# A change to a kernel

A Trainium2 kernel in Tile for eight cores. Each change is traced through the code before it is run; then its result is given, and at the end why.

## The inputs

From the reference program:

~~~python
D_MODEL = 1024
BATCH = 1
SEQ = 1024
DEPTH = 1
DEC_BATCH = 1
DEC_SEQ = 1024
PAST_LEN = 128
GRID_W = 64
N_ATTN_HEADS = 8
ATTN_HEAD_DIM = 64
D_ATTN = N_ATTN_HEADS * ATTN_HEAD_DIM
WIN_ROWS_MAX = 8
WIN_COLS = 16
D_SSD = D_MODEL
SSD_HEAD_DIM = 64
N_SSD_HEADS = D_SSD // SSD_HEAD_DIM
SSD_GROUPS = 2
SSD_HEADS_PER_GROUP = N_SSD_HEADS // SSD_GROUPS
SSD_STATE = 128
SSD_CONV_W = 5
SSD_CHUNK = 128
D_XBC = D_SSD + 2 * SSD_GROUPS * SSD_STATE
DT_MIN = 1e-3
DT_MAX = 1e-1
D_MIX = D_ATTN + D_SSD
D_IN = 3 * D_ATTN + D_SSD + D_XBC + 2 * N_SSD_HEADS
D_FF = 2816
FFN_CONV_W = 3
EPS = 1e-6
kernel_name = 'hybrid_natten_ssd_encoder'
_drawn_inputs = setup_float32
def setup_float32(seed: int = 0) -> dict:
    key = jax.random.key(0)
    ks = jax.random.split(key, 24)
    f32 = jnp.float32
    def nrm(k, shape, scale):
        return jax.random.normal(k, shape, f32) * scale
    def gain(k, shape):
        return 1.0 + 0.05 * jax.random.normal(k, shape, f32)
    dt0 = jnp.exp(jax.random.uniform(ks[12], (DEPTH, 2, N_SSD_HEADS), f32, math.log(DT_MIN), math.log(DT_MAX)))
    return {
        'x_prompt': nrm(ks[0], (BATCH, SEQ, D_MODEL), 1.0),
        'x_sample': nrm(ks[1], (DEC_BATCH, DEC_SEQ, D_MODEL), 1.0),
        'norm_mix_pre': gain(ks[2], (DEPTH, D_MODEL)),
        'norm_mix_post': gain(ks[3], (DEPTH, D_MODEL)),
        'w_in': nrm(ks[4], (DEPTH, D_MODEL, D_IN), D_MODEL ** -0.5),
        'attn_rpb': nrm(ks[5], (DEPTH, N_ATTN_HEADS, 2 * WIN_ROWS_MAX - 1, 2 * WIN_COLS - 1), 0.02),
        'attn_out_norm': gain(ks[6], (DEPTH, D_ATTN)),
        'ssd_conv_w': nrm(ks[7], (DEPTH, SSD_CONV_W, D_XBC), SSD_CONV_W ** -0.5),
        'ssd_conv_b': nrm(ks[8], (DEPTH, D_XBC), 0.02),
        'ssd_dt_bias': dt0 + jnp.log(-jnp.expm1(-dt0)),
        'ssd_a_log': jnp.log(jax.random.uniform(ks[9], (DEPTH, 2, N_SSD_HEADS), f32, 1.0, 16.0)),
        'ssd_d': gain(ks[10], (DEPTH, N_SSD_HEADS)),
        'ssd_norm': gain(ks[11], (DEPTH, D_SSD)),
        'w_out': nrm(ks[13], (DEPTH, D_MIX, D_MODEL), D_MIX ** -0.5),
        'norm_ffn_pre': gain(ks[14], (DEPTH, D_MODEL)),
        'norm_ffn_post': gain(ks[15], (DEPTH, D_MODEL)),
        'w_gate': nrm(ks[16], (DEPTH, D_MODEL, D_FF), D_MODEL ** -0.5),
        'w_up': nrm(ks[17], (DEPTH, D_MODEL, D_FF), D_MODEL ** -0.5),
        'ffn_conv_w': nrm(ks[18], (DEPTH, FFN_CONV_W, D_FF), FFN_CONV_W ** -0.5),
        'ffn_conv_b': nrm(ks[19], (DEPTH, D_FF), 0.02),
        'w_down': nrm(ks[20], (DEPTH, D_FF, D_MODEL), D_FF ** -0.5),
    }
def setup_float32(seed=0):
    import zlib
    import numpy as np
    out = dict(_drawn_inputs(seed))
    spreads = {}
    factors = {'attn_rpb': 6.246, 'ssd_d': 3.333, 'ffn_conv_b': 5.063, 'ssd_conv_b': 3.192}
    for name, (base, spread) in spreads.items():
        noise = np.random.default_rng([zlib.crc32(name.encode()), seed]).standard_normal(out[name].shape)
        drawn = base * np.exp(spread * noise) if base else spread * noise
        out[name] = __import__('jax').numpy.asarray(drawn.astype(out[name].dtype))
    for name, factor in factors.items():
        out[name] = (out[name] * factor).astype(out[name].dtype)
    return out
def setup_inputs():
    return {k: jnp.asarray(v).astype(jnp.bfloat16) for k, v in setup_float32(0).items()}
~~~

## The kernel

This version passes the check below.

~~~python
import numpy as np
import ml_dtypes
import concourse.bass as bass
from concourse import mybir
from concourse.kernels.custom_comms.operand import DstId, remote_transfer
from concourse.kernels.custom_comms.subchip_allgather import plan
from concourse.libnrt import PhysicalAddress
BF = mybir.dt.bfloat16
F32 = mybir.dt.float32
AF = mybir.ActivationFunctionType
ALU = mybir.AluOpType
AX = mybir.AxisListType
SYNC = mybir.DependencyInfo(mybir.DependencyClass.Sync, mybir.DependencyReason.DATA)
NOSYNC = mybir.DependencyInfo(mybir.DependencyClass.NoSync, mybir.DependencyReason.DATA)
EPS = 1e-6
SEQ = 1024
DM = 1024
DFF = 2816
NF = DFF // 128
NEG = -30000.0
C_Q, C_K, C_V, C_DT, C_X, C_Z = 0, 128, 256, 384, 392, 776
NW = 1032
def input_shard_spec():
    return {}
def _const_bf():
    p = np.arange(128)
    q = p % 64
    start = np.clip(q - 8, 0, 48)
    kc = np.arange(64)
    inside = (kc[None, :] >= start[:, None]) & (kc[None, :] < start[:, None] + 16)
    cmask = np.where(inside, 0.0, NEG).astype(np.float32)
    return cmask.astype(ml_dtypes.bfloat16)
def _const_f32():
    p = np.arange(128)
    tu = (p[:, None] <= p[None, :]).astype(np.float32)
    tl = (p[:, None] >= p[None, :]).astype(np.float32)
    ones = np.ones((128, 128), np.float32)
    k = np.arange(128)
    m24 = ((k[:, None] < 24) & (k[:, None] % 8 == np.arange(8)[None, :])).astype(np.float32)
    half = np.full((128, 1), -0.5, np.float32)
    return np.concatenate([tu, tl, ones, m24, half], axis=1)
def _const_rows():
    out = np.zeros((96, 8, 1024), np.float32)
    for k in range(24):
        out[k, k % 8, :] = -1.0
    pair = (np.arange(1024) % 128) // 2
    for i in range(64):
        out[24 + i, 0:4, :] = np.where(pair < i, NEG, 0.0)
        out[24 + i, 4:8, :] = np.where(pair > i, NEG, 0.0)
    return out.astype(ml_dtypes.bfloat16)
def _const_l():
    out = np.zeros((128, 1024), np.float32)
    out[0:24] = 1.0
    pair = (np.arange(1024) % 128) // 2
    for i in range(64):
        out[56 + i] = pair == i
    return out.astype(ml_dtypes.bfloat16)
def _const_edge():
    m = np.ones((8, 4), np.float32)
    m[0, 0] = m[0, 2] = 0.0
    m[7, 1] = m[7, 3] = 0.0
    return m
def kernel(tc, ins, outs):
    nc = tc.nc
    V, S, G, T = nc.vector, nc.scalar, nc.gpsimd, nc.tensor
    groups = [list(range(8))]
    pid = nc.partition_id()
    quarter = pid % 4
    grp = quarter // 2
    par = pid % 2
    cbf_d = nc.inline_tensor(_const_bf(), name="cbf")
    cf_d = nc.inline_tensor(_const_f32(), name="cf32")
    crow_d = nc.inline_tensor(_const_rows(), name="crow")
    lrow_d = nc.inline_tensor(_const_l(), name="lrow")
    cedge_d = nc.inline_tensor(_const_edge(), name="cedge")
    toep_d = nc.dram_tensor("toep", [64, 30 * 127], BF)
    def w2(name):
        return ins[name][0]
    def chain(prev, cur):
        if prev is not None:
            tc.add_manual_dep(cur.ins, prev.ins.name, NOSYNC, reason="bank order")
        return cur
    with (
        tc.tile_pool(name="persist", bufs=1) as pp,
        tc.tile_pool(name="psum", bufs=2, space=bass.MemoryType.PSUM) as psp,
    ):
        def ps(tag, shape, dt=F32):
            return psp.tile(shape, dt, name="ps_" + tag, tag=tag)
        def exchange(dst, src, **how):
            with tc.collective(replica_groups=groups, shared_outs=[dst], sems=1) as cc:
                inc = cc.remote_dma_broadcast_einops(dst, src, remote_sem=cc.sems[0], **how)
                cc.wait_inc(cc.sems[0], inc, acquire=[dst])
        ident = pp.tile([128, 128], BF, name="ident")[:]
        ones = pp.tile([128, 128], BF, name="ones")[:]
        cmask = pp.tile([128, 64], BF, name="cmask")[:]
        cf = pp.tile([128, 393], F32, name="cf_s")
        tu, tl, onesf, m24 = cf[:, 0:128], cf[:, 128:256], cf[:, 256:384], cf[:, 384:392]
        wout = pp.tile([128, 12, 1024], BF, name="wout", tag="wo")
        vecs = pp.tile([128, 64], F32, name="vecs")
        gb = pp.tile([128, 16], BF, name="gb")
        vecf = pp.tile([128, 88], F32, name="vecf")
        gpost = pp.tile([128, 1024], BF, name="gpost")
        xT = pp.tile([128, 8, 2, 130], BF, name="xT")
        RA = pp.tile([128, 8, 130], BF, name="RA")
        RS = pp.tile([128, 8, 260], BF, name="RS")
        MS = pp.tile([128, 8, 2, 130], BF, name="MS")
        sqa = pp.tile([128, 2, 4, 130], BF, name="sqa")
        epst = pp.tile([128, 1], F32, name="epst")
        nhalf = pp.tile([128, 1], F32, name="nhalf")
        V.memset(nhalf[:], -0.5)
        V.memset(epst[:], EPS)
        poolX = tc.tile_pool(name="xbuf", bufs=1, side="right")
        px = poolX.__enter__()
        poolA = tc.tile_pool(name="mixA", bufs=1, side="right")
        pa = poolA.__enter__()
        poolB = tc.tile_pool(name="mixB", bufs=1)
        pb = poolB.__enter__()
        xs_t = px.tile([128, 8, 1024], BF, name="xs_t", tag="xs")
        W = pa.tile([128, 8, NW], BF, name="W")
        hT = pa.tile([128, 8, 1024], BF, name="hT")
        raw = pa.tile([128, 3, 1028], BF, name="raw")
        rows0 = pb.tile([8, 128], BF, name="rows0")
        def vec_rows(name):
            return ins[name][0].rearrange("(r p) -> r p", p=128)
        G.dma_start(out=rows0[:], in_=vec_rows("norm_mix_pre"))
        win = w2("w_in").rearrange("(k p) c -> p k c", p=128)
        G.dma_start(out=W[:, :, 0:128], in_=win[:, :, bass.ds(quarter * 128, 128)])
        G.memset(ident, 1.0)
        G.affine_select(out=ident, in_=ident, pattern=[[1, 128]], compare_op=ALU.is_equal, fill=0.0,
                        base=0, channel_multiplier=-1)
        S.preload_act_table_set("natural_log_exp_and_others")
        V.memset(ones, 1.0)
        def load_w(c0, n, off):
            nc.sync.dma_start(out=W[:, :, c0:c0 + n], in_=win[:, :, off])
        with tc.If(pid < 4) as cmp:
            for t in range(8):
                nc.sync.dma_start(out=xs_t[:, t, :], in_=ins["x_prompt"][0, t * 128:(t + 1) * 128, :])
        with cmp.Else():
            for t in range(8):
                nc.sync.dma_start(out=xs_t[:, t, :], in_=ins["x_sample"][0, t * 128:(t + 1) * 128, :])
        load_w(C_K, 128, bass.ds(quarter * 128 + 512, 128))
        load_w(C_V, 128, bass.ds(quarter * 128 + 1024, 128))
        load_w(C_DT, 4, bass.ds(quarter * 4 + 4096, 4))
        load_w(C_DT + 4, 4, bass.ds(quarter * 4 + 4112, 4))
        dtp_raw = pb.tile([128, 2, 2, 4], BF, name="dtp_raw")
        nc.sync.dma_start(out=dtp_raw[:, 0], in_=w2("ssd_dt_bias")[:, bass.ds(quarter * 4, 4)].partition_broadcast(128))
        nc.sync.dma_start(out=dtp_raw[:, 1], in_=w2("ssd_a_log")[:, bass.ds(quarter * 4, 4)].partition_broadcast(128))
        nc.sync.dma_start(out=cf[:], in_=cf_d[:, :])
        load_w(C_X + 256, 128, bass.ds(grp * 128 + par * 256 + 3584, 128))
        load_w(C_X, 256, bass.ds(quarter * 256 + 2560, 256))
        rows2 = pb.tile([88, 128], BF, name="rows2")
        rpbs = pb.tile([30, 127], BF, name="rpbs")
        V.memset(rpbs[:], 0.0)
        G.dma_start(out=rpbs[:, 48:79], in_=w2("attn_rpb").rearrange("h a b -> (h a) b")[bass.ds(quarter * 30, 30), :])
        G.dma_start(out=cmask, in_=cbf_d[:, :])
        G.dma_start(out=toep_d[:, :].rearrange("q (r c) -> r q c", r=30),
                    in_=rpbs[:].unsqueeze(1).to_broadcast([30, 64, 127]))
        rows1 = pb.tile([64, 128], BF, name="rows1")
        V.memset(rows1[:], 0.0)
        def rowload(dst, r0, n, src):
            G.dma_start(out=dst[r0:r0 + n, :], in_=src)
        cwv, cbv = w2("ssd_conv_w"), ins["ssd_conv_b"][0]
        offs = [quarter * 256, quarter * 256 + 128, grp * 128 + par * 256 + 1024]
        for i, o in enumerate(offs):
            rowload(rows1, 8 + 5 * i, 5, cwv[:, bass.ds(o, 128)])
            rowload(rows1, 28 + i, 1, cbv[bass.ds(o, 128)].unsqueeze(0))
        rowload(rows1, 32, 4, vec_rows("attn_out_norm"))
        rowload(rows1, 36, 8, vec_rows("ssd_norm"))
        rowload(rows1, 44, 8, vec_rows("norm_mix_post"))
        rowload(rows1, 52, 8, vec_rows("norm_ffn_pre"))
        bias = pb.tile([128, 15, 64], BF, name="bias")
        for h in range(2):
            src = bass.AP(toep_d, 63 + h * 15 * 127, [[30 * 127 - 1, 64], [127, 15], [1, 64]])
            G.dma_start(out=bias[64 * h:64 * h + 64, :, :], in_=src)
        load_w(C_Z, 256, bass.ds(quarter * 256 + 1536, 256))
        dsk = pb.tile([128, 2], BF, name="dsk")
        dvec = ins["ssd_d"][0]
        for h in range(2):
            src = dvec[bass.ds(quarter * 4, 4)].rearrange("(a b) -> b a", b=2)[h:h + 1, :]
            nc.sync.dma_start(out=dsk[64 * h:64 * h + 64, :], in_=src.partition_broadcast(64).squeeze(1))
        L = pb.tile([128, 1024], BF, name="L")
        qblk_t = pp.tile([128, 2, 8, 130], BF, name="qblk", tag="sq")
        qblk = qblk_t[:].rearrange("p a b c -> p (a b c)")[:, 0:2048].rearrange("p (r q) -> p r q", r=16)
        xtp = pb.tile([128, 8, 2, 384], BF, name="xtp")
        MA = pb.tile([128, 8, 130], BF, name="MA")
        V.memset(qblk, 0.0)
        for c in range(3):
            G.memset(raw[:, c, 0:2], 0.0)
            G.memset(raw[:, c, 1026:1028], 0.0)
        G.memset(xtp[:], 0.0)
        for t in (MA, MS):
            G.memset(t[:], 0.0)
        xres = pb.tile([128, 2, 1024], BF, name="xres")
        xh = pb.tile([4, 1024], BF, name="xh")
        edge = pb.tile([4, 1], F32, name="edge")
        fcw = w2("ffn_conv_w").rearrange("t (f p) -> t f p", p=128)
        for t in range(3):
            rowload(rows2, 22 * t, 22, fcw[t])
        rowload(rows2, 66, 22, vec_rows("ffn_conv_b"))
        g8 = pb.tile([128, 8], F32, name="g8")
        pg8 = ps("o", [128, 8], BF)
        ss = pb.tile([128, 8], F32, name="ss")
        zs = pb.tile([128, 2, 1024], BF, name="zs")
        rstd = pb.tile([128, 8], F32, name="rstd")
        def scale_w(c0, c1, after=None):
            for k in range(8):
                chain(after, V.tensor_scalar(out=W[:, k, c0:c1], in0=W[:, k, c0:c1], scalar1=g8[:, k:k + 1], scalar2=None, op0=ALU.mult))
        copies, lastt = [], [None]
        def front(t):
            xn = xs_t[:, t, :]
            if t not in (1, 3):
                S.activation(out=zs[:, 0, :], in_=xn, func=AF.Square, accum_out=ss[:, t:t + 1])
            else:
                V.scalar_tensor_tensor(out=zs[:, 1, :], in0=xn, scalar=1.0, in1=xn, op0=ALU.mult, op1=ALU.mult,
                                       accum_out=ss[:, t:t + 1])
            S.activation(out=ss[:, t:t + 1], in_=ss[:, t:t + 1], func=AF.Ln, bias=epst[:], scale=1.0 / DM)
            S.activation(out=rstd[:, t:t + 1], in_=ss[:, t:t + 1], func=AF.Exp, scale=-0.5)
            chain(copies[t - 2] if t >= 2 else None,
                  V.tensor_scalar(out=xn, in0=xn, scalar1=rstd[:, t:t + 1], scalar2=None, op0=ALU.mult))
            pt = ps("tp", [128, 8, 128], BF)
            for k in range(8):
                lastt[0] = T.transpose(out=pt[:, k, :], in_=xn[:, k * 128:(k + 1) * 128], identity=ident)
            copies.append(V.tensor_copy(out=hT[:, :, t * 128:(t + 1) * 128], in_=pt[:]))
            return copies[-1]
        last_mm = [None]
        def proj(c0, half):
            p = ps("pj", [128, 512])
            for k in range(8):
                last_mm[0] = T.matmul(out=p[:], lhsT=W[:, k, c0:c0 + 128], rhs=hT[:, k, half * 512:(half + 1) * 512],
                         start=(k == 0), stop=(k == 7))
            return p
        kT = pb.tile([128, 1024], BF, name="kT")
        VE = pb.tile([128, 8, 128], BF, name="VE")
        VO = pb.tile([128, 7, 128], BF, name="VO")
        dx = pb.tile([128, 8, 8], F32, name="dx")
        dtb = pb.tile([128, 8], F32, name="dtb")
        av = pb.tile([128, 8], F32, name="av")
        def b8(ap, n=8):
            return ap.unsqueeze(1).to_broadcast([128, n, 8])
        def vproj(t0, n):
            p = ps("pj", [128, 3, 136])
            prev = None
            for t in range(n):
                for k in range(8):
                    tok = (t0 + t) * 128
                    prev = chain(prev, T.matmul(out=p[:, t, :], lhsT=hT[:, k, tok:tok + 128],
                                                rhs=W[:, k, C_V:C_V + 136], start=(k == 0), stop=(k == 7)))
            S.activation(out=VE[:, t0:t0 + n, :], in_=p[:, 0:n, 0:128], func=AF.Copy)
            V.tensor_tensor(out=dx[:, t0:t0 + n, :], in0=p[:, 0:n, 128:136], in1=b8(dtb[:], n), op=ALU.add)
            return prev
        def qproj(hf):
            p = proj(C_Q, hf)
            for h in range(2):
                r = slice(64 * h, 64 * h + 64)
                c = S.activation(out=qblk[r, hf * 8:hf * 8 + 8, 64 * h:64 * h + 64],
                                 in_=p[r, :].rearrange("p (r q) -> p r q", q=64), func=AF.Copy, scale=0.125)
            return c
        def kproj(hf):
            p = proj(C_K, hf)
            V.tensor_copy(out=kT[:, hf * 512:(hf + 1) * 512], in_=p[:])
        for t in range(4):
            done = front(t)
        chain(lastt[0], T.transpose(out=pg8[:], in_=rows0[:], identity=ident[0:8, 0:8]))
        chain(done, V.tensor_copy(out=g8[:], in_=pg8[:]))
        scale_w(C_Q, C_K, done)
        qproj(0)
        for t in range(4, 8):
            done = front(t)
        scale_w(C_K, C_V, done)
        qcopy = qproj(1)
        kproj(0)
        scale_w(C_V, C_X, done)
        kproj(1)
        lastq = last_mm[0]
        Rr = px.tile([128, 8, 1024], BF, name="Rr", tag="xs")
        nc.sync.dma_start(out=L[:], in_=lrow_d[:, :])
        nc.sync.dma_start(out=Rr[32:128, :, :], in_=crow_d[:, :, :])
        pv = ps("o", [128, 64], BF)
        chain(lastq, T.transpose(out=pv[:], in_=rows1[:], identity=ident[0:64, 0:64]))
        V.tensor_copy(out=vecs[:], in_=pv[:])
        V.tensor_scalar(out=vecs[:, 8:32], in0=vecs[:, 8:32], scalar1=0.5, scalar2=None, op0=ALU.mult)
        dskf = pb.tile([128, 2], F32, name="dskf")
        chain(done, V.tensor_copy(out=dskf[:], in_=dsk[:]))
        dgD = pb.tile([128, 2, 128], BF, name="dgD")
        for i in range(2):
            V.tensor_scalar(out=dgD[:, i, :], in0=ident, scalar1=dskf[:, i:i + 1], scalar2=None, op0=ALU.mult)
        chain(done, V.tensor_tensor(out=bias[:], in0=bias[:], in1=cmask.unsqueeze(1).to_broadcast([128, 15, 64]), op=ALU.add))
        chain(done, V.tensor_copy(out=dtb[:], in_=dtp_raw[:, 0].rearrange("p a b -> p (a b)")))
        vproj(0, 3)
        vproj(3, 3)
        scale_w(C_X + 256, C_X + 384, done)
        scale_w(C_X, C_X + 256, done)
        scale_w(C_Z, NW, done)
        chain(qcopy, S.activation(out=av[:], in_=dtp_raw[:, 1].rearrange("p a b -> p (a b)"), func=AF.Exp))
        V.tensor_scalar(out=av[:], in0=av[:], scalar1=-1.0, scalar2=None, op0=ALU.mult)
        lastv = vproj(6, 2)
        nc.sync.dma_start(out=VO[0:64, :, :], in_=VE[64:128, 0:7, :])
        nc.sync.dma_start(out=VO[64:128, :, :], in_=VE[0:64, 1:8, :])
        dl = pb.tile([128, 8, 8], F32, name="dl")
        dt = pb.tile([128, 8, 8], F32, name="dt")
        da = pb.tile([128, 8, 8], F32, name="da")
        ldt = pb.tile([128, 8, 8], F32, name="ldt")
        V.tensor_scalar(out=dl[:], in0=dx[:], scalar1=40.0, scalar2=None, op0=ALU.min)
        S.activation(out=dl[:], in_=dl[:], func=AF.Exp)
        S.activation(out=dl[:], in_=dl[:], func=AF.Ln, bias=1.0)
        V.tensor_tensor(out=dt[:], in0=dx[:], in1=dl[:], op=ALU.max)
        V.tensor_scalar(out=ldt[:], in0=dt[:], scalar1=1e-30, scalar2=None, op0=ALU.max)
        S.activation(out=ldt[:], in_=ldt[:], func=AF.Ln)
        V.tensor_tensor(out=da[:], in0=dt[:], in1=b8(av[:]), op=ALU.mult)
        V.tensor_scalar(out=da[:], in0=da[:], scalar1=-70.0, scalar2=None, op0=ALU.max)
        gps = ps("o", [128, 3, 64])
        daf = da[:].rearrange("p c k -> p (c k)")
        prev = None
        for i, m in enumerate((tu, tl, onesf)):
            prev = chain(prev, T.matmul(out=gps[:, i, :], lhsT=m, rhs=daf, start=True, stop=True))
        Gt = pb.tile([128, 8, 8], F32, name="Gt")
        Gs = pb.tile([128, 8, 8], F32, name="Gs")
        tot = pb.tile([128, 8, 8], F32, name="tot")
        gv = gps[:].rearrange("p i (c k) -> p i c k", c=8)
        V.tensor_copy(out=Gt[:, :, 0:4], in_=gv[:, 0, :, 0:4])
        V.tensor_copy(out=Gt[:, :, 4:8], in_=gv[:, 1, :, 4:8])
        V.tensor_copy(out=tot[:], in_=gv[:, 2])
        sp = pb.tile([128, 8, 56], BF, name="sp")
        rem = pb.tile([128, 8, 8], F32, name="rem")
        V.tensor_tensor(out=Gs[:], in0=Gt[:], in1=ldt[:], op=ALU.subtract)
        G.memset(sp[:], 0.0)
        for src, o in ((Gt, 0), (Gs, 32)):
            V.tensor_copy(out=sp[:, :, o:o + 8], in_=src[:])
            V.tensor_tensor(out=rem[:], in0=src[:], in1=sp[:, :, o:o + 8], op=ALU.subtract)
            V.tensor_copy(out=sp[:, :, o + 8:o + 16], in_=rem[:])
            V.tensor_tensor(out=sp[:, :, o + 16:o + 24], in0=rem[:], in1=sp[:, :, o + 8:o + 16], op=ALU.subtract)
        pr = ps("o", [56, 1024], BF)
        for c in range(8):
            T.transpose(out=pr[:, c * 128:(c + 1) * 128], in_=sp[:, c, :], identity=ident)
        arow = pb.tile([32, 1024], BF, name="arow")
        V.tensor_copy(out=arow[:], in_=pr[0:32, :])
        S.activation(out=L[32:56, :], in_=pr[32:56, :], func=AF.Copy)
        for b in range(8):
            V.tensor_scalar(out=Rr[0:32, b, :], in0=arow[:], scalar1=m24[0:32, b:b + 1], scalar2=None, op0=ALU.mult)
        Q2 = pb.tile([128, 8, 8], F32, name="Q2")
        Q3 = pb.tile([128, 8, 8], F32, name="Q3")
        Qt = pb.tile([128, 8, 8], F32, name="Qt")
        V.tensor_tensor(out=Q2[:], in0=tot[:], in1=Gt[:], op=ALU.subtract)
        S.activation(out=Q2[:], in_=Q2[:], func=AF.Exp)
        V.tensor_tensor(out=Q2[:], in0=Q2[:], in1=dt[:], op=ALU.mult)
        S.activation(out=Q3[:], in_=Gt[:], func=AF.Exp)
        S.activation(out=Qt[:], in_=tot[:], func=AF.Exp)
        def attention(r2):
            O = ps("o", [128, 2, 128])
            prev = None
            for rr in range(2):
                r = r2 * 2 + rr
                rs = min(max(r - 4, 0), 8)
                ro = rs - r + 7
                sc = ps("sc", [128, 512])
                T.matmul(out=sc[:], lhsT=ident, rhs=bias[:, ro:ro + 8, :], start=True, stop=False)
                T.matmul(out=sc[:], lhsT=qblk[:, r, :], rhs=kT[:, rs * 64:rs * 64 + 512], start=False, stop=True)
                mx = pb.tile([128, 1], F32, name="mx", bufs=4)
                sm = pb.tile([128, 1], F32, name="sm", bufs=4)
                P = pb.tile([128, 512], BF, name="P", bufs=3)
                V.reduce_max(out=mx[:], in_=sc[:], axis=AX.X, negate=True)
                S.activation(out=P[:], in_=sc[:], func=AF.Exp, bias=mx[:], accum_out=sm[:])
                V.reciprocal(out=sm[:], in_=sm[:])
                V.tensor_scalar(out=P[:], in0=P[:], scalar1=sm[:], scalar2=None, op0=ALU.mult)
                ptp = ps("tp", [128, 4, 128], BF)
                for i in range(4):
                    T.transpose(out=ptp[:, i, :], in_=P[:, i * 128:(i + 1) * 128], identity=ident)
                PT = pb.tile([128, 4, 128], BF, name="PT", bufs=3)
                if rr == 0:
                    V.tensor_copy(out=PT[:], in_=ptp[:])
                else:
                    S.activation(out=PT[:], in_=ptp[:], func=AF.Copy)
                for i in range(4):
                    vt = VE[:, rs // 2 + i, :] if rs % 2 == 0 else VO[:, (rs - 1) // 2 + i, :]
                    prev = chain(prev, T.matmul(out=O[:, rr, :], lhsT=vt, rhs=PT[:, i, :],
                                                start=(i == 0), stop=(i == 3)))
            S.activation(out=MA[0:64, r2, 1:129].rearrange("p (a q) -> p a q", a=2), in_=O[0:64, :, 0:64], func=AF.Copy)
            V.tensor_copy(out=MA[64:128, r2, 1:129].rearrange("p (a q) -> p a q", a=2), in_=O[64:128, :, 64:128])
        xbc = pb.tile([128, 2, 1024], BF, name="xbc")
        own = pa.tile([128, 1024], BF, name="own")
        BC = pb.tile([128, 2, 1024], BF, name="BC")
        convd = [xbc[:, 0, :], xbc[:, 1, :], own[:]]
        tanhs = []
        def conv(c):
            dg = pb.tile([128, 5, 128], BF, name="dg%d" % c)
            for t in range(5):
                (G if c == 1 else V).tensor_scalar(out=dg[:, t, :], in0=ident, scalar1=vecs[:, 8 + 5 * c + t:9 + 5 * c + t],
                                scalar2=None, op0=ALU.mult)
            for hf in range(2):
                p = proj(C_X + 128 * c, hf)
                V.tensor_copy(out=raw[:, c, 2 + hf * 512:2 + (hf + 1) * 512], in_=p[:])
            for hf in range(2):
                p = ps("pj", [128, 512])
                for t in range(5):
                    T.matmul(out=p[:], lhsT=dg[:, t, :], rhs=raw[:, c, hf * 512 + t:hf * 512 + t + 512],
                             start=(t == 0), stop=(t == 4))
                u = pb.tile([128, 512], BF, name="u", bufs=2)
                th = pb.tile([128, 512], BF, name="th", bufs=2)
                S.activation(out=u[:], in_=p[:], func=AF.Identity, bias=vecs[:, 28 + c:29 + c])
                tanhs.append(S.activation(out=th[:], in_=p[:], func=AF.Tanh, bias=vecs[:, 28 + c:29 + c]))
                V.scalar_tensor_tensor(out=convd[c][:, hf * 512:(hf + 1) * 512], in0=th[:], scalar=1.0, in1=u[:],
                                       op0=ALU.add, op1=ALU.mult)
        def zgate(c):
            for hf in range(2):
                p = proj(C_Z + 128 * c, hf)
                th = pb.tile([128, 512], BF, name="th", bufs=2)
                tanhs.append(S.activation(out=th[:], in_=p[:], func=AF.Tanh, scale=0.5))
                V.scalar_tensor_tensor(out=zs[:, c, hf * 512:(hf + 1) * 512], in0=th[:], scalar=1.0, in1=p[:],
                                       op0=ALU.add, op1=ALU.mult)
        def pair_exchange():
            with tc.collective(replica_groups=groups, shared_outs=[BC[:]], sems=2) as cc:
                passed = cc.remote_sem_update_broadcast(cc.sems[1]).ins
                for arm in tc.SwitchCoreId([mybir.EngineType.Pool], n=128):
                    me = plan(2, arm.node_id_4 & 1)[arm.pa.phys]
                    sends = []
                    for w in me.writes:
                        pa_ = PhysicalAddress.from_phys(w.dst)
                        sends.append(remote_transfer(dst_ids=[DstId(rid=pa_.rid, pnc=pa_.pnc)], dma_engine_mask=w.engines,
                                                     remote_sem=cc.sems[0].sem, src=own[:], dst=BC[:, me.rank, :]))
                    cc.remote_dma_fused(sends)
                cc.wait_inc(cc.sems[0], 16, acquire=[BC[:]])
                cc.wait_inc(cc.sems[1], passed.remote_sem_inc(), acquire=[BC[:]])
        btok = pb.tile([128, 8, 128], BF, name="btok")
        xtv = xtp[:].rearrange("p c a (h x) -> p c a h x", h=2)
        def bc(ap):
            return ap.unsqueeze(2).to_broadcast([128, 4, 64])
        def tokmajor(c):
            tk = slice(c * 128, (c + 1) * 128)
            p = ps("tp", [128, 3, 128], BF)
            for i in range(3):
                T.transpose(out=p[:, i, :], in_=(xbc[:, i, tk] if i < 2 else BC[:, 0, tk]), identity=ident)
            V.tensor_copy(out=xtv[:, c, :, :, 0:64], in_=p[:, 0:2, :].rearrange("p a (h e) -> p a h e", h=2))
            return S.activation(out=btok[:, c, :], in_=p[:, 2, :], func=AF.Copy)
        Gms = []
        def fold(k, eng, after):
            if eng is S:
                f = S.activation(out=wout[:, k, :], in_=wout[:, k, :], func=AF.Copy, scale=vecs[:, 32 + k:33 + k])
            else:
                f = eng.tensor_scalar(out=wout[:, k, :], in0=wout[:, k, :], scalar1=vecs[:, 32 + k:33 + k], scalar2=None,
                                      op0=ALU.mult)
            chain(after, f)
        def ssd_e(c):
            tk = slice(c * 128, (c + 1) * 128)
            E = pb.tile([128, 2, 4, 128], BF, name="E", bufs=2)
            for d in range(2):
                p = ps("sc", [128, 4, 128])
                T.matmul(out=p[:], lhsT=L[:, tk], rhs=Rr[:, 4 * d:4 * d + 4, tk], start=True, stop=True)
                S.activation(out=E[:, d], in_=p[:], func=AF.Exp)
                sg = 1 - 2 * d
                lastaff[0] = G.affine_select(out=E[:, d], in_=E[:, d], pattern=[[0, 4], [sg, 128]], compare_op=ALU.is_ge, fill=0.0,
                                base=0, channel_multiplier=-sg)
            Gm = pb.tile([128, 4, 128], BF, name="Gm", bufs=8)
            (G if c < 4 else V).tensor_tensor(out=Gm[:], in0=E[:, 0], in1=E[:, 1], op=ALU.add)
            Gms.append(Gm)
        def ssd_cb(c4):
            p = ps("sc", [128, 4, 128])
            prev = None
            for i in range(4):
                c = c4 * 4 + i
                tk = slice(c * 128, (c + 1) * 128)
                prev = chain(prev, T.matmul(out=p[:, i, :], lhsT=BC[:, 0, tk], rhs=BC[:, 1, tk], start=True, stop=True))
            CB = pb.tile([128, 4, 128], BF, name="CB", bufs=2)
            S.activation(out=CB[:], in_=p[:], func=AF.Copy)
            for i in range(4):
                Gm = Gms[c4 * 4 + i]
                V.tensor_tensor(out=Gm[:], in0=Gm[:], in1=CB[:, i, :].unsqueeze(1).to_broadcast([128, 4, 128]), op=ALU.mult)
        S_in = pb.tile([128, 8, 2, 256], BF, name="S_in")
        G.memset(S_in[:, 0, 0, :], 0.0)
        G.memset(S_in[:, 7, 1, :], 0.0)
        last = [None, None]
        lastxq = [None]
        lastaff = [None]
        def ssd_state(i):
            for d in range(2):
                c = i if d == 0 else 7 - i
                xq = pb.tile([128, 256], BF, name="xq%d" % d, bufs=2)
                lastxq[0] = G.tensor_tensor(out=xq[:].rearrange("p (a h e) -> p a h e", a=2, h=2), in0=xtv[:, c, :, :, 0:64],
                                in1=Q2[:, c, 4 * d:4 * d + 4].rearrange("p (a h) -> p a h", a=2).unsqueeze(3).to_broadcast([128, 2, 2, 64]),
                                op=ALU.mult)
                sp_ = ps("o", [128, 256])
                T.matmul(out=sp_[:], lhsT=btok[:, c, :], rhs=xq[:], start=True, stop=(i == 0))
                if i > 0:
                    dec = pb.tile([128, 256], BF, name="dec%d" % d, bufs=2)
                    V.tensor_tensor(out=dec[:].rearrange("p (h e) -> p h e", h=4), in0=last[d].rearrange("p (h e) -> p h e", h=4),
                                    in1=bc(Qt[:, c, 4 * d:4 * d + 4]), op=ALU.mult)
                    T.matmul(out=sp_[:], lhsT=ident, rhs=dec[:], start=False, stop=True)
                cn = i + 1 if d == 0 else 6 - i
                S.activation(out=S_in[:, cn, d, :], in_=sp_[:], func=AF.Copy)
                last[d] = S_in[:, cn, d, :]
        def ssd_chunk(c, after=None, after2=None):
            tk = slice(c * 128, (c + 1) * 128)
            Gm = Gms[c]
            po = ps("tp", [128, 8, 64])
            T.matmul(out=po[:], lhsT=BC[:, 1, tk], rhs=S_in[:, c].rearrange("p d e -> p (d e)"), start=True, stop=True)
            yo = pb.tile([128, 8, 64], BF, name="yo", bufs=2)
            chain(after, V.tensor_tensor(out=yo[:], in0=po[:], in1=Q3[:, c, :].unsqueeze(2).to_broadcast([128, 8, 64]), op=ALU.mult))
            yp = ps("sc", [128, 2, 128])
            prev = None
            for a in range(2):
                prev = chain(prev, T.matmul(out=yp[:, a, :], lhsT=dgD[:, a, :], rhs=xbc[:, a, tk], start=True, stop=False))
                for h in range(2):
                    prev = chain(prev, T.matmul(out=yp[:, a, :], lhsT=xtp[:, c, a, 128 * h:128 * h + 128], rhs=Gm[:, 2 * a + h, :],
                                                start=False, stop=False))
                for d in range(2):
                    prev = chain(prev, T.matmul(out=yp[:, a, :], lhsT=yo[:, 4 * d + 2 * a:4 * d + 2 * a + 2, :].rearrange("p a b -> p (a b)"),
                                                rhs=ident, start=False, stop=(d == 1)))
            return chain(after2, V.scalar_tensor_tensor(out=MS[:, c, :, 1:129], in0=yp[:], scalar=0.5, in1=zs[:, :, tk],
                                                        op0=ALU.mult, op1=ALU.mult))
        conv(2)
        pair_exchange()
        attention(0)
        ssd_e(0)
        conv(0)
        ssd_e(1)
        ssd_e(2)
        attention(1)
        conv(1)
        ssd_e(3)
        ssd_e(4)
        for i in range(4):
            tokmajor(i)
            bt = tokmajor(7 - i)
        wov = w2("w_out").rearrange("(k p) c -> p k c", p=128)
        vo = nc.sync.dma_start(out=wout[:, 0:4, :], in_=wov[:, 0:4, :])
        tc.add_manual_dep(vo.ins, bt.ins.name, SYNC, reason="queue order")
        for i in range(1, 3):
            vo = chain(vo, nc.sync.dma_start(out=wout[:, 4 * i:4 * i + 4, :], in_=wov[:, 4 * i:4 * i + 4, :]))
        chain(vo, nc.sync.dma_start(out=gpost[:], in_=ins["norm_ffn_post"][0].partition_broadcast(128)))
        chain(vo, nc.sync.dma_start(out=edge[:], in_=cedge_d[bass.ds(pid, 1), :].rearrange("a b -> b a")))
        for s, n in enumerate(("x_prompt", "x_sample")):
            chain(vo, nc.sync.dma_start(out=xres[:, s, :], in_=ins[n][0, bass.ds(pid * 128, 128), :]))
            chain(vo, nc.sync.dma_start(out=xh[2 * s:2 * s + 1, :], in_=ins[n][0, bass.ds((pid * 128 + 1023) % 1024, 1), :]))
            chain(vo, nc.sync.dma_start(out=xh[2 * s + 1:2 * s + 2, :], in_=ins[n][0, bass.ds((pid * 128 + 128) % 1024, 1), :]))
        ssd_state(0)
        attention(2)
        ssd_state(1)
        ssd_e(5)
        ssd_state(2)
        attention(3)
        ssd_state(3)
        ssd_e(6)
        ssd_state(4)
        attention(4)
        ssd_state(5)
        ssd_e(7)
        ssd_state(6)
        attention(5)
        zgate(0)
        ssd_cb(0)
        attention(6)
        ssd_cb(1)
        zgate(1)
        attention(7)
        V.tensor_copy(out=MA[:, 0:7, 129:130], in_=MA[:, 1:8, 1:2])
        mac = V.tensor_copy(out=MA[:, 1:8, 0:1], in_=MA[:, 0:7, 128:129])
        exchange(RA[:], MA[:], rearrange="R P S F -> S P R F")
        pre = S.preload_act_table_set("natural_log_exp_and_others")
        for t in tanhs:
            chain(t, pre)
        for k in range(4):
            fold(k, S, pre)
            fold(k + 8, G, lastaff[0])
        for k in range(4, 8):
            fold(k, S, pre)
        poolA.__exit__(None, None, None)
        poolC = tc.tile_pool(name="wgp", bufs=1, side="right")
        pc = poolC.__enter__()
        wg = pc.tile([128, 8, DFF], BF, name="wg")
        wgv = w2("w_gate").rearrange("(k p) c -> p k c", p=128)
        def load_wg(i0, i1, after=None):
            for i in range(i0, i1):
                sl = slice(i * 352, (i + 1) * 352)
                d = nc.sync.dma_start(out=wg[:, :, sl], in_=wgv[:, :, sl])
                if after is not None:
                    tc.add_manual_dep(d.ins, after.ins.name, SYNC, reason="queue order")
        load_wg(0, 3)
        def rstd_of(p, n, scale):
            w = p.shape[1] if len(p.shape) == 2 else p.shape[1] * p.shape[2]
            r = pp.tile([128, 260], F32, name="rf", bufs=2)
            rb = pp.tile([128, 260], BF, name="rb", bufs=3)
            S.activation(out=r[:, 0:n], in_=p, func=AF.Ln, bias=epst[:], scale=scale)
            last = S.activation(out=rb[:, 0:n], in_=r[:, 0:n], func=AF.Exp, scale=-0.5)
            return rb[:, 0:n], last
        NA = RA[:].rearrange("p (s j) t -> p s j t", s=2)
        def ra_norm():
            sqi = V.tensor_tensor(out=sqa[:].rearrange("p s j t -> p (s j) t"), in0=RA[:], in1=RA[:], op=ALU.mult)
            pst = ps("o", [128, 2, 130])
            prev = None
            for s in range(2):
                for j in range(4):
                    prev = chain(prev, T.matmul(out=pst[:, s, :], lhsT=ones, rhs=sqa[:, s, j, :], start=(j == 0), stop=(j == 3)))
            ra, _ = rstd_of(pst[:].rearrange("p s t -> p (s t)"), 260, 1.0 / 512)
            for s in range(2):
                nai = V.tensor_tensor(out=NA[:, s], in0=RA[:, 4 * s:4 * s + 4, :],
                                in1=ra[:, s * 130:s * 130 + 130].unsqueeze(1).to_broadcast([128, 4, 130]), op=ALU.mult)
            return sqi, nai
        sqi = nai = None
        for c in (3, 4, 2, 5, 1, 6, 0, 7):
            msw = ssd_chunk(c, sqi if c == 0 else None, nai if c == 7 else None)
            if c == 4:
                load_wg(3, 5, msw)
            if c == 6:
                sqi, nai = ra_norm()
        pv2 = ps("o", [128, 88], BF)
        T.transpose(out=pv2[:], in_=rows2[:], identity=ident[0:88, 0:88])
        V.tensor_copy(out=vecf[:], in_=pv2[:])
        V.tensor_copy(out=MS[:, 0:7, :, 129:130], in_=MS[:, 1:8, :, 1:2])
        V.tensor_copy(out=MS[:, 1:8, :, 0:1], in_=MS[:, 0:7, :, 128:129])
        exchange(RS[:], MS[:].rearrange("p s a t -> p s (a t)"), rearrange="R P S F -> S P R F")
        chain(mac, V.tensor_scalar(out=xh[:], in0=xh[:], scalar1=edge[:], scalar2=None, op0=ALU.mult))
        for s in range(2):
            p = ps("tp", [128, 8, 128], BF)
            for k in range(8):
                T.transpose(out=p[:, k, :], in_=xres[:, s, k * 128:(k + 1) * 128], identity=ident)
            xtc = S.activation(out=xT[:, :, s, 1:129], in_=p[:], func=AF.Copy)
        p = ps("tp", [128, 8, 4], BF)
        for k in range(8):
            T.transpose(out=p[:, k, :], in_=xh[:, k * 128:(k + 1) * 128], identity=ident[0:4, 0:4])
        for s in range(2):
            V.tensor_copy(out=xT[:, :, s, 0:130:129], in_=p[:, :, 2 * s:2 * s + 2])
        V.tensor_copy(out=gb[:], in_=vecs[:, 44:60])
        poolB.__exit__(None, None, None)
        poolD = tc.tile_pool(name="ffn", bufs=1)
        pd = poolD.__enter__()
        wu = pd.tile([128, 8, DFF], BF, name="wu")
        wd0 = pd.tile([128, 11, 1024], BF, name="wd0")
        wuv = w2("w_up").rearrange("(k p) c -> p k c", p=128)
        for i in range(8):
            sl = slice(i * 352, (i + 1) * 352)
            if i >= 3:
                load_wg(i + 2, i + 3, xtc) if i < 6 else None
            d = nc.sync.dma_start(out=wu[:, :, sl], in_=wuv[:, :, sl])
            tc.add_manual_dep(d.ins, xtc.ins.name, SYNC, reason="queue order")
        wdv = w2("w_down").rearrange("(f p) c -> p f c", p=128)
        nc.sync.dma_start(out=wd0[:], in_=wdv[:, 0:11, :])
        RSf = RS[:].rearrange("p (s j) (a t) -> p s (j a) t", j=4, a=2)
        NS = RSf
        sqs = pp.tile([128, 2, 8, 130], BF, name="sqs", tag="sq")
        mtag = (("pj", "pj", "o"), ("sc", "sc", "tp"))
        mb = [[ps(mtag[s][b], [128, 3, 130]) for b in range(3)] for s in range(2)]
        mprev = [[None] * 3 for s in range(2)]
        def wo_part(s, k0, terms):
            for m in range(8):
                b = m // 3
                for i, t in enumerate(terms):
                    k = k0 + i
                    mprev[s][b] = chain(mprev[s][b], T.matmul(out=mb[s][b][:, m % 3, :], lhsT=wout[:, k, m * 128:(m + 1) * 128],
                                                              rhs=t, start=(k == 0 and m % 3 == 0),
                                                              stop=(k == 11 and m in (2, 5, 7))))
        wo_part(0, 0, [NA[:, 0, j, :] for j in range(4)])
        V.tensor_tensor(out=sqs[:, 0], in0=RSf[:, 0], in1=RSf[:, 0], op=ALU.mult)
        S.activation(out=sqs[:, 1], in_=RSf[:, 1], func=AF.Square)
        mo = pd.tile([128, 2, 8, 130], BF, name="mo")
        x2 = pd.tile([128, 2, 8, 130], BF, name="x2")
        h2 = pd.tile([128, 8, 2, 130], BF, name="h2")
        sq1 = pp.tile([128, 2, 8, 130], BF, name="sq1", tag="sq")
        lastexp = None
        def ssd_norm(s):
            pst = ps("o", [128, 2, 130])
            prev = mprev[0][2] if s == 0 else None
            for g in range(2):
                for j in range(4):
                    prev = chain(prev, T.matmul(out=pst[:, g, :], lhsT=ones, rhs=sqs[:, s, 4 * g + j, :], start=(j == 0), stop=(j == 3)))
            rg, _ = rstd_of(pst[:].rearrange("p g t -> p (g t)"), 260, 1.0 / 512)
            V.tensor_tensor(out=NS[:, s].rearrange("p (g j) t -> p g j t", g=2), in0=RSf[:, s].rearrange("p (g j) t -> p g j t", g=2),
                            in1=rg.rearrange("p (g t) -> p g t", g=2).unsqueeze(2).to_broadcast([128, 2, 4, 130]), op=ALU.mult)
            return prev
        def evac(s):
            for b in range(3):
                n = min(3, 8 - 3 * b)
                ms = slice(3 * b, 3 * b + n)
                V.tensor_tensor(out=mo[:, s, ms, :], in0=mb[s][b][:, 0:n, :],
                                in1=gb[:, ms].unsqueeze(2).to_broadcast([128, n, 130]), op=ALU.mult)
                S.activation(out=sq1[:, s, ms, :], in_=mb[s][b][:, 0:n, :], func=AF.Square)
        def feat_rstd(src):
            p = ps("o", [128, 130])
            for m in range(8):
                T.matmul(out=p[:], lhsT=ones, rhs=src[:, m, :], start=(m == 0), stop=(m == 7))
            return rstd_of(p[:], 130, 1.0 / DM)
        def resid(s):
            def b8_(ap):
                return ap.unsqueeze(1).to_broadcast([128, 8, 130])
            r1, _ = feat_rstd(sq1[:, s])
            V.tensor_tensor(out=mo[:, s], in0=mo[:, s], in1=b8_(r1), op=ALU.mult)
            V.tensor_tensor(out=x2[:, s], in0=mo[:, s], in1=xT[:, :, s, :], op=ALU.add)
            for k in range(8):
                if k % 2 == 0:
                    V.tensor_scalar(out=mo[:, s, k, :], in0=x2[:, s, k, :], scalar1=vecs[:, 52 + k:53 + k], scalar2=None, op0=ALU.mult)
                else:
                    S.activation(out=mo[:, s, k, :], in_=x2[:, s, k, :], func=AF.Copy, scale=vecs[:, 52 + k:53 + k])
            V.tensor_tensor(out=sq1[:, s, 0:4], in0=x2[:, s, 0:4], in1=x2[:, s, 0:4], op=ALU.mult)
            S.activation(out=sq1[:, s, 4:8], in_=x2[:, s, 4:8], func=AF.Square)
            r2, last = feat_rstd(sq1[:, s])
            V.tensor_tensor(out=h2[:, :, s, :], in0=mo[:, s], in1=b8_(r2), op=ALU.mult)
            return last, r2
        late = px.tile([128, 8192], BF, name="late", tag="xs")
        aT = late[:, 0:NF * 256].rearrange("p (f s t) -> p f s t", f=NF, s=2)
        x2t = late[:, NF * 256:NF * 256 + 2048].rearrange("p (s d) -> p s d", s=2)
        def ffn_mm(f, pg, pu, s):
            cs = slice(f * 128, (f + 1) * 128)
            hg = mo[:, s] if s is not None else h2[:].rearrange("p k s t -> p k (s t)")
            hu = mo[:, s, :, 1:129] if s is not None else h2[:, :, :, 1:129]
            return ([(pg, wg[:, k, cs], hg[:, k], k) for k in range(8)] + [(pu, wu[:, k, cs], hu[:, k], k) for k in range(8)])
        def taps(f, c1, c2, pgv, n):
            S.activation(out=c1, in_=pgv[..., 0:n], func=AF.Identity, scale=vecf[:, f:f + 1], bias=vecf[:, 66 + f:67 + f])
            V.scalar_tensor_tensor(out=c2, in0=pgv[..., 1:n + 1], scalar=vecf[:, 22 + f:23 + f], in1=c1, op0=ALU.mult, op1=ALU.add)
            V.scalar_tensor_tensor(out=c2, in0=pgv[..., 2:n + 2], scalar=vecf[:, 44 + f:45 + f], in1=c2, op0=ALU.mult, op1=ALU.add)
        F0 = 3
        c2s = {}
        def ffn_head(s):
            pg = ps(("pj", "sc")[s], [128, F0, 130])
            pu = ps(("tp", "tp")[s], [128, F0, 128])
            pgp = pup = None
            c1 = pd.tile([128, F0, 128], F32, name="c1h")
            c2 = pd.tile([128, F0, 128], F32, name="c2h", bufs=2)
            pgs = pd.tile([128, F0, 130], F32, name="pgs")
            for f in range(F0):
                for i, (p, w, h, k) in enumerate(ffn_mm(f, pg[:, f, :], pu[:, f, :], s)):
                    mm = T.matmul(out=p, lhsT=w, rhs=h, start=(k == 0), stop=(k == 7))
                    if i < 8:
                        pgp = chain(pgp, mm)
                    else:
                        pup = chain(pup, mm)
            V.tensor_tensor(out=pgs[:], in0=pg[:], in1=r2s[s].unsqueeze(1).to_broadcast([128, F0, 130]), op=ALU.mult)
            for f in range(F0):
                taps(f, c1[:, f, :], c2[:, f, :], pgs[:, f, :], 128)
            c2s[s] = (c2, pu)
        def ffn_head2(s):
            c2, pu = c2s[s]
            ge = pd.tile([128, F0, 128], BF, name="geh")
            chain(lastexp, S.activation(out=ge[:], in_=c2[:], func=AF.Gelu_apprx_tanh))
            V.tensor_tensor(out=ge[:], in0=ge[:], in1=r2s[s][:, 1:129].unsqueeze(1).to_broadcast([128, F0, 128]), op=ALU.mult)
            V.tensor_tensor(out=aT[:, 0:F0, s, :], in0=ge[:], in1=pu[:], op=ALU.mult)
        mprev[1] = [ssd_norm(0)] * 3
        wo_part(1, 0, [NA[:, 1, j, :] for j in range(4)])
        wo_part(0, 4, [NS[:, 0, i, :] for i in range(8)])
        ssd_norm(1)
        evac(0)
        wo_part(1, 4, [NS[:, 1, i, :] for i in range(8)])
        r2s = {}
        _, r2s[0] = resid(0)
        evac(1)
        ffn_head(0)
        lastexp, r2s[1] = resid(1)
        ffn_head2(0)
        ffn_head(1)
        ffn_head2(1)
        wd1 = pp.tile([128, 11, 1024], BF, name="wd1", tag="wo")
        wds = (wd0, wd1)
        nc.sync.dma_start(out=wd1[:], in_=wdv[:, 11:22, :])
        lastg = None
        for f in range(F0, NF):
            pg = ps(("pj", "sc")[f % 2], [128, 2, 130])
            pu = ps(("tp", "o")[f % 2], [128, 2, 128])
            for p, w, h, k in ffn_mm(f, pg[:].rearrange("p s t -> p (s t)"), pu[:], None):
                T.matmul(out=p, lhsT=w, rhs=h, start=(k == 0), stop=(k == 7))
            c1 = pd.tile([128, 2, 128], F32, name="c1", bufs=2)
            c2 = pd.tile([128, 2, 128], F32, name="c2", bufs=2)
            ge = pd.tile([128, 2, 128], BF, name="ge", bufs=2)
            taps(f, c1[:], c2[:], pg[:], 128)
            lastg = S.activation(out=ge[:], in_=c2[:], func=AF.Gelu_apprx_tanh)
            V.tensor_tensor(out=aT[:, f], in0=ge[:], in1=pu[:], op=ALU.mult)
            if f == F0 + 2:
                for s in range(2):
                    p = ps("o", [128, 8, 128], BF)
                    for k in range(8):
                        T.transpose(out=p[:, k, :], in_=x2[:, s, k, 1:129], identity=ident)
                    V.tensor_copy(out=x2t[:, s, :], in_=p[:].rearrange("p a b -> p (a b)"))
        chain(lastg, S.preload_act_table_set("natural_log_exp_and_others"))
        ot = pp.tile([128, 2, 8, 130], BF, name="ot", tag="sq")
        ot = ot[:].rearrange("p a b c -> p (a b c)")[:, 0:2048].rearrange("p (s n d) -> p s n d", s=2, n=2)
        poolC.__exit__(None, None, None)
        poolE = tc.tile_pool(name="outp", bufs=1, side="right")
        pe = poolE.__enter__()
        got = [[pe.tile([128, 8, 512], BF, name="got%d%d" % (s, n)) for n in range(2)] for s in range(2)]
        with tc.collective(replica_groups=groups, shared_outs=[got[s][n][:] for s in range(2) for n in range(2)], sems=4) as cc:
            for s in range(2):
                po = [ps("pj", [128, 512]), ps("sc", [128, 512])]
                acc = pd.tile([128, 2], F32, name="acc", bufs=2)
                rs_ = pd.tile([128, 1], F32, name="rs_", bufs=2)
                for n in range(2):
                    for f in range(NF):
                        T.matmul(out=po[n][:], lhsT=aT[:, f, s, :], rhs=wds[f // 11][:, f % 11, n * 512:(n + 1) * 512],
                                 start=(f == 0), stop=(f == NF - 1))
                    jk = pd.tile([128, 512], BF, name="jk", bufs=1)
                    S.activation(out=jk[:], in_=po[n][:], func=AF.Square, accum_out=acc[:, n:n + 1])
                V.tensor_tensor(out=rs_[:], in0=acc[:, 0:1], in1=acc[:, 1:2], op=ALU.add)
                S.activation(out=rs_[:], in_=rs_[:], func=AF.Ln, bias=epst[:], scale=1.0 / DM)
                S.activation(out=rs_[:], in_=rs_[:], func=AF.Exp, scale=-0.5)
                for n in range(2):
                    cs = slice(n * 512, (n + 1) * 512)
                    fo = pd.tile([128, 512], BF, name="fo", bufs=2)
                    V.scalar_tensor_tensor(out=fo[:], in0=po[n][:], scalar=rs_[:], in1=gpost[:, cs], op0=ALU.mult, op1=ALU.mult)
                    V.tensor_tensor(out=ot[:, s, n, :], in0=fo[:], in1=x2t[:, s, cs], op=ALU.add)
                    inc = cc.remote_dma_broadcast_einops(got[s][n][:], ot[:, s, n, :], remote_sem=cc.sems[2 * s + n], repeat="R P F -> S P R F")
                    cc.wait_inc(cc.sems[2 * s + n], inc, acquire=[got[s][n][:]])
                    nc.sync.dma_start(out=outs[s][0].rearrange("(r p) d -> p r d", p=128)[:, :, cs], in_=got[s][n][:])
        poolE.__exit__(None, None, None)
        poolX.__exit__(None, None, None)
        poolD.__exit__(None, None, None)
~~~

## The check

Each version is built for the chip and then run in the instruction-level simulator with its race detector on. The run must end, and the outputs must be finite and agree with the reference within bounds. A version can fail by a data race, a semaphore race, a deadlock, NaN or inf, wrong values, a read of memory that it has not written, or a refusal by the build. The simulator fills memory that was never written with NaN and refuses most reads of bytes that still belong to an earlier tile. Tile gives a tile its slot at its first write; tiles of one tag take their slots in the order in which the code first writes them, while other ready work may be reordered; a deadlock over slots is found when the kernel is built. The race detector takes semaphore waits and drains, with what follows from them, as order. Queue order serves between TensorE's matmuls and transposes, except in the row-tile case below; on another engine it does not order a compute instruction's write after an earlier compute instruction's read, whatever the distance. It also counts as data races, when nothing orders them, two engines on one PSUM bank and 32-partition quadrant, reads included; two matmuls from different row tiles of one tiling mode into one bank and quadrant; and two Pool instructions in which different Q7 cores both read or both write the same 16 partitions, the cores being counted from each operand's start partition. A wait on an engine's compute instruction covers its earlier compute instructions. Most reads of SBUF or PSUM bytes last written under another tensor's name are refused, padding included.

## Change 1, to the kernel above

~~~diff
--- before.py
+++ after.py
@@ -4,7 +4,7 @@
 from concourse import mybir
 from concourse.kernels.custom_comms.operand import DstId, remote_transfer
 from concourse.kernels.custom_comms.subchip_allgather import plan
-from concourse.libnrt import PhysicalAddress
+from concourse.libnrt import PhysicalAddress, get_dma_mask_from_physical, logical_to_physical_core_id
 BF = mybir.dt.bfloat16
 F32 = mybir.dt.float32
 AF = mybir.ActivationFunctionType
@@ -772,6 +772,16 @@
         poolC.__exit__(None, None, None)
         poolE = tc.tile_pool(name="outp", bufs=1, side="right")
         pe = poolE.__enter__()
+        def to_first(cc, sem, dst, src):
+            for arm in tc.SwitchCoreId([mybir.EngineType.Pool], n=512):
+                rank = arm.logical % 8
+                phys = [logical_to_physical_core_id(arm.logical - rank + r, arm.node_id_4 & 1, trn_type="TRN2") for r in range(8)]
+                masks = [get_dma_mask_from_physical(p_, phys[0]) for p_ in phys]
+                first = PhysicalAddress.from_phys(phys[0])
+                cc.remote_dma(dst[:, rank, :], src, remote_sem=sem, pid=first.pnc, routing_id=first.rid,
+                              dma_engine_mask=masks[rank])
+                if rank == 0:
+                    cc.wait_inc(sem, sum(bin(m_).count("1") for m_ in masks), acquire=[dst[:]])
         got = [[pe.tile([128, 8, 512], BF, name="got%d%d" % (s, n)) for n in range(2)] for s in range(2)]
         with tc.collective(replica_groups=groups, shared_outs=[got[s][n][:] for s in range(2) for n in range(2)], sems=4) as cc:
             for s in range(2):
@@ -792,9 +802,9 @@
                     fo = pd.tile([128, 512], BF, name="fo", bufs=2)
                     V.scalar_tensor_tensor(out=fo[:], in0=po[n][:], scalar=rs_[:], in1=gpost[:, cs], op0=ALU.mult, op1=ALU.mult)
                     V.tensor_tensor(out=ot[:, s, n, :], in0=fo[:], in1=x2t[:, s, cs], op=ALU.add)
-                    inc = cc.remote_dma_broadcast_einops(got[s][n][:], ot[:, s, n, :], remote_sem=cc.sems[2 * s + n], repeat="R P F -> S P R F")
-                    cc.wait_inc(cc.sems[2 * s + n], inc, acquire=[got[s][n][:]])
-                    nc.sync.dma_start(out=outs[s][0].rearrange("(r p) d -> p r d", p=128)[:, :, cs], in_=got[s][n][:])
+                    to_first(cc, cc.sems[2 * s + n], got[s][n], ot[:, s, n, :])
+                    with tc.If(pid == 0):
+                        nc.sync.dma_start(out=outs[s][0].rearrange("(r p) d -> p r d", p=128)[:, :, cs], in_=got[s][n][:])
         poolE.__exit__(None, None, None)
         poolX.__exit__(None, None, None)
         poolD.__exit__(None, None, None)
~~~

### Trace

1. Hunks in order.
 - Import hunk: adds `get_dma_mask_from_physical` and `logical_to_physical_core_id`.
 - Second hunk: defines `to_first`, a Pool switch of up to 512 arms. Each arm sends one `[128, 512]` BF source to `dst[:, rank, :]` on the group's first core. Only arms with `rank == 0` wait, on the given semaphore.
 - Third hunk: replaces the broadcast and its wait by `to_first(...)`, and puts the output DMA under `tc.If(pid == 0)`. It touches `got00`..`got11` (pool `outp`), `ot`, `cc.sems[0..3]` and `outs[0..1]`. No tag, PSUM tile or shape changes.

2. Destination and shapes. Each `got[s][n]` is `[128, 8, 512]` BF, 8192 bytes per partition, four of them as before. The call passes the tile itself, and `dst[:, rank, :]` is `[128, 512]`, 1024 bytes per partition. The source `ot[:, s, n, :]` is also `[128, 512]`. For rank 0 the bytes are 0..1023 of each partition, for rank 3 they are 3072..4095, for rank 7 they are 7168..8191. The eight writes tile the 8192 bytes with no overlap. The old form `repeat="R P F -> S P R F"` also put the sender in the middle dimension, so the layout read by `rearrange("(r p) d -> p r d", p=128)` is unchanged.

3. Does the rank agree with the token rows? Rows come from `bass.ds(pid * 128, 128)` in `xres`, while placement comes from `arm.logical % 8`. With the group `list(range(8))`, logical ids 0..7 give ranks 0..7, the same as `pid`. For logical 3, `arm.logical - rank + r` runs over 0..7, so `phys[0]` belongs to logical 0. For logical 11 it runs over 8..15, again the first of its eight. Token blocks therefore land in their order.

4. Semaphore counts. The sender of rank r uses `dma_engine_mask=masks[rank]`, and the receiver waits for `sum(bin(m_).count("1") for m_ in masks)`. The Trainium skill's DMA page says the semaphore counts the participating engines' last descriptors, and that only the full count says all data have landed. If each set bit of a mask gives one increment, the awaited sum is the total over all eight senders, so no proper subset can meet it. The passing `pair_exchange` has the same kind of raw `dma_engine_mask=w.engines` with a constant 16 for its wait. How `cc.remote_dma` counts a mask is not printed, so that premise stays with the builder.

5. Can two transfers share a semaphore? The loop gives `2 * s + n`: 0, 1, 2, 3 for (0,0), (0,1), (1,0), (1,1). Each is used once, by one message from every core. A fast core that has already sent (1,1) increments sems[3], which cannot satisfy the wait on sems[0]. No mixture arises.

6. Who orders the output DMA after remote writes? In the rank 0 arm, `cc.wait_inc(..., acquire=[dst[:]])` names the whole tile, and the following `nc.sync.dma_start` reads `got[s][n][:]`. Tile records the acquire as an access to that tile and gives SP a wait on Pool. On cores 1..7 the Pool arm has no wait, but `with tc.If(pid == 0)` skips the read. So no core reads a `got` it did not receive, and core 0 reads all eight slices.

7. Could a remote write hit bytes still used by an earlier tile? `poolC.__exit__` precedes `poolE`, so `got` may lie over `wg` on core 0, and a fast core 5 could finish early. The collective still lists all four tiles in `shared_outs`, which is the line that makes peers hold their sends until the destination is ready. The list is unchanged. Its ready signals go out on core 0 once its own `wg` reads are released.

8. The removed wait. Previously every core waited for eight senders per message; now cores 1..7 wait for none. `pair_exchange`, which also has partial traffic, adds `cc.remote_sem_update_broadcast(cc.sems[1])` and a wait for it. Is that needed here? There, two further `exchange` collectives and this one follow, so a core running ahead could send the next ready signal before a peer has consumed the last one. After this collective only pool exits follow; no later collective exists. Core 0 still waits for every sender on all four semaphores. What the kernel tail does with semaphores is not printed.

9. Deadlock. Core 0's Pool blocks on sems[0] inside its arm until ranks 1..7 send. Those sends depend only on their own `ot` slice and on readiness. Message (0,1) needs `fo` and V work, with no Pool step between. No core other than 0 waits for data, so there is no cycle across cores. On core 0 its own send stands before its wait: `cc.remote_dma` precedes `if rank == 0`.

10. Is `ot` reused? Its slot has tag `sq`, and no later tile takes that tag. The slices of (s, n) are disjoint, each written once by `V.tensor_tensor(out=ot[:, s, n, :], ...)` and read once by that core's arm. No write follows a pending read.

11. Control flow legality. `SwitchCoreId([mybir.EngineType.Pool], n=...)` with transfers inside is already built in `pair_exchange`, and an `If` over `pid` with SP DMAs inside exists at the load of `xs_t`. New are the count 512, a `wait_inc` placed inside an arm, and the single `cc.remote_dma` in place of `remote_dma_fused`. The wait is a Pool operation in a switch over Pool, so engine membership agrees. A self-send with `get_dma_mask_from_physical(phys[0], phys[0])` is the least familiar argument. The Trainium skill does not say what mask that gives.

12. What do the outputs of cores 1..7 hold? Their `outs[0]` and `outs[1]` are never written now. If each core owns an output copy and all copies are compared, unwritten memory would show as NaN. The check speaks of "the outputs" without naming a core, and core 0 holds a complete result. The printed lines do not decide which copy is read; this is the largest open risk.

13. Weighing. No certain fault follows from the printed lines. The riskiest new access is core 0's SP read of `got[s][n][:]`, closed by `cc.wait_inc(sem, sum(...), acquire=[dst[:]])`. Remaining dangers, in order, are NaN from the untouched outputs on seven cores, then a refusal of the switch arms. A narrow forecast is that the version passes.

Verdict before the run: it passes the check (chance of passing: 56 in 100).

### Result

The version passed the check.

## Why change 1 passed

A near version read memory that it had not written, or went out of bounds:

~~~text
concourse.bass_interp.WorkerFailure: Worker process crashed during simulation: 3 (exit code 1), 6 (exit code 1), 7 (exit code 1)
Worker 3 raised RuntimeError: Attempt to read data for sbuf tensor got00_2768 (id: 296) accessed memory that's potentially conflicting with
- wg_1578 (line 568, id: 198)
(The other workers' errors are in this exception's `raised`, and on stderr.)
~~~

From that version to this one:

~~~diff
--- before.py
+++ after.py
@@ -804,5 +804,6 @@
                     V.tensor_tensor(out=ot[:, s, n, :], in0=fo[:], in1=x2t[:, s, cs], op=ALU.add)
                     to_first(cc, cc.sems[2 * s + n], got[s][n], ot[:, s, n, :])
-                    nc.sync.dma_start(out=outs[s][0].rearrange("(r p) d -> p r d", p=128)[:, :, cs], in_=got[s][n][:])
+                    with tc.If(pid == 0):
+                        nc.sync.dma_start(out=outs[s][0].rearrange("(r p) d -> p r d", p=128)[:, :, cs], in_=got[s][n][:])
         poolE.__exit__(None, None, None)
         poolX.__exit__(None, None, None)
~~~

The place most likely to break is the read of `got[s][n][:]` by `nc.sync.dma_start`. `to_first` sends every slice to the first core only, so on cores 1 to 7 nothing ever writes `got`. `with tc.If(pid == 0):` keeps the read off those cores.

The near version lacks that line, and the three crashed workers listed are 3, 6 and 7, none of them core 0. Worker 3 reports a read of `got00` over bytes still belonging to `wg`: `poolC.__exit__` frees `wg`, `poolE` lies on the same side, and no write has given the bytes the new name. Only worker 3's text is shown; the same cause for 6 and 7 is likely. The deciding rule is the checker's: most reads of SBUF or PSUM bytes last written under another tensor's name are refused, this DMA's read of `got` among them.

On core 0 the eight 1024-byte slices fill the 8192 bytes. `cc.wait_inc(sem, ..., acquire=[dst[:]])` makes the later read wait for the summed count. It executes nothing itself; a dependent after the switch waits for the largest count over the arms, here one from a `rank == 0` arm, and the join pads the other arms up to it, so cores 1 to 7 are not left short of a count. Each message has its own semaphore, `2 * s + n`, so no other message can meet that wait.

The trace in hindsight. Step 6 decided it: `with tc.If(pid == 0)` skips the read where nothing arrives.

Step 9 is false: "Core 0's Pool blocks on sems[0] inside its arm". The default `wait_inc` only declares a count and holds no engine; the deadlock question closes anyway, more simply. Step 11 is false for the same reason: "The wait is a Pool operation". So is step 1 in "Only arms with `rank == 0` wait": those arms only announce the count. Step 6 is false in "gives SP a wait on Pool": the read waits for the semaphore's count.

Step 7's timing of ready signals, and the mask premises of steps 4 and 11, rested on unprinted lines. The pass settles, for the simulator, the mask count, the switch arms and step 12's doubt about outputs on cores 1 to 7. On the chip: not run.

To carry over. When a broadcast becomes a send to one core, check every later read of the destination on the other cores: where nothing else writes it, a read left unguarded there finds bytes that nobody wrote under that name.
